# A change to a kernel

A Trainium2 kernel in Tile for eight cores. Each change is traced through the code before it is run; then its result is given, and at the end why.

## The inputs

From the reference program:

~~~python
D_MODEL = 2048
BATCH = 1
SEQ = 128
DEPTH = 1
DEC_BATCH = 1
DEC_SEQ = 512
PAST_LEN = 256
GRID_W = 64
HEAD_DIM = 128
ATTN_WIDTH = D_MODEL // 2
NA_HEADS = ATTN_WIDTH // HEAD_DIM
POOL_WIDTH = D_MODEL - ATTN_WIDTH
POOL_GROUPS = 4
POOL_GROUP_WIDTH = POOL_WIDTH // POOL_GROUPS
POOL_WINDOWS = (2, 4, 8, 16)
MIX_WIDTH = ATTN_WIDTH + POOL_WIDTH
IN_WIDTH = 3 * ATTN_WIDTH + POOL_WIDTH
WIN_R_MAX = 8
WIN_C = 16
STRIP_C = 2 * WIN_C
Q_BLOCK = 128
D_FF = ((8 * D_MODEL + 3 * 256 - 1) // (3 * 256)) * 256
EPS = 1e-6
NEG = -1e30
kernel_name = "hybrid_natten_poolmix_flow_step"
_drawn_inputs = setup_float32
def setup_float32(seed: int = 0) -> dict:
    key = jax.random.key(0)
    ks = jax.random.split(key, 24)
    f32 = jnp.float32
    def nrm(k, shape, scale):
        return jax.random.normal(k, shape, f32) * scale
    def gain(k, shape):
        return 1.0 + 0.05 * jax.random.normal(k, shape, f32)
    return {
        "x_prompt": nrm(ks[0], (BATCH, SEQ, D_MODEL), 1.0),
        "x_sample": nrm(ks[1], (DEC_BATCH, DEC_SEQ, D_MODEL), 1.0),
        "cache_k": nrm(ks[2], (DEC_BATCH, DEPTH, PAST_LEN, NA_HEADS, HEAD_DIM), 1.0),
        "cache_v": nrm(ks[3], (DEC_BATCH, DEPTH, PAST_LEN, NA_HEADS, HEAD_DIM), 1.0),
        "c": nrm(ks[4], (DEC_BATCH, D_MODEL), 1.0),
        "c_ctx": nrm(ks[5], (D_MODEL,), 1.0),
        "w_ada": nrm(ks[6], (DEPTH, D_MODEL, 6 * D_MODEL), 0.5 * D_MODEL ** -0.5),
        "b_ada": nrm(ks[7], (DEPTH, 6 * D_MODEL), 0.02),
        "norm1_g": gain(ks[8], (DEPTH, D_MODEL)),
        "w_in": nrm(ks[9], (DEPTH, D_MODEL, IN_WIDTH), D_MODEL ** -0.5),
        "q_norm_g": gain(ks[10], (DEPTH, HEAD_DIM)),
        "k_norm_g": gain(ks[11], (DEPTH, HEAD_DIM)),
        "rpb": nrm(ks[12], (DEPTH, NA_HEADS, 2 * WIN_R_MAX - 1, 2 * WIN_C - 1), 0.1),
        "w_pool": nrm(ks[13], (DEPTH, POOL_GROUPS, POOL_GROUP_WIDTH, POOL_GROUP_WIDTH), POOL_GROUP_WIDTH ** -0.5),
        "pool_scale": gain(ks[14], (DEPTH, POOL_WIDTH)),
        "out_norm_attn_g": gain(ks[15], (DEPTH, ATTN_WIDTH)),
        "out_norm_pool_g": gain(ks[16], (DEPTH, POOL_WIDTH)),
        "w_out": nrm(ks[17], (DEPTH, MIX_WIDTH, D_MODEL), MIX_WIDTH ** -0.5),
        "norm2_g": gain(ks[18], (DEPTH, D_MODEL)),
        "w_gate": nrm(ks[19], (DEPTH, D_MODEL, D_FF), D_MODEL ** -0.5),
        "w_up": nrm(ks[20], (DEPTH, D_MODEL, D_FF), D_MODEL ** -0.5),
        "w_down": nrm(ks[21], (DEPTH, D_FF, D_MODEL), D_FF ** -0.5),
    }
def setup_float32(seed=0):
    import zlib
    import numpy as np
    out = dict(_drawn_inputs(seed))
    spreads = {}
    factors = {'q_norm_g': 7.568,
     'rpb': 7.637,
     'pool_scale': 5.6,
     'out_norm_attn_g': 5.533,
     'out_norm_pool_g': 5.673,
     'norm2_g': 4.224}
    for name, (base, spread) in spreads.items():
        noise = np.random.default_rng([zlib.crc32(name.encode()), seed]).standard_normal(out[name].shape)
        drawn = base * np.exp(spread * noise) if base else spread * noise
        out[name] = __import__('jax').numpy.asarray(drawn.astype(out[name].dtype))
    for name, factor in factors.items():
        out[name] = (out[name] * factor).astype(out[name].dtype)
    return out
def setup_inputs():
    return {k: jnp.asarray(v).astype(jnp.bfloat16) for k, v in setup_float32(0).items()}
~~~

## The kernel

This version passes the check below.

~~~python
import numpy as np
import ml_dtypes
import concourse.bass as bass
import concourse.tile as tile
from concourse import mybir
BF = mybir.dt.bfloat16
F32 = mybir.dt.float32
AF = mybir.ActivationFunctionType
OP = mybir.AluOpType
AX = mybir.AxisListType
GROUPS = [list(range(8))]
EIGHT = ("core_a", "core_b", "hbm")
K = 1024
EPS = 1e-6
P2 = 48 * K
PH = 69 * K
P3 = 90 * K
P4 = 122 * K
P5 = 147 * K
KEYT = {0: [0, 1], 1: [0, 1, 2], 2: [1, 2, 3], 3: [2, 3]}
CHUNKS = ([4, 0, 1], [2, 3])
def input_shard_spec():
    return {
        "cache_k": (None, None, None, EIGHT, None),
        "cache_v": (None, None, None, EIGHT, None),
        "rpb": (None, EIGHT, None, None),
        "w_pool": (None, ("core_a", "core_b"), None, "hbm"),
        "pool_scale": (None, EIGHT),
        "out_norm_attn_g": (None, EIGHT),
        "out_norm_pool_g": (None, EIGHT),
        "w_out": (None, None, EIGHT),
        "norm2_g": (None, EIGHT),
        "w_gate": (None, None, EIGHT),
        "w_up": (None, None, EIGHT),
        "w_down": (None, None, EIGHT),
    }
def _bf(a):
    return np.ascontiguousarray(a).astype(ml_dtypes.bfloat16)
def _raw_pos():
    cb, r, c = np.meshgrid(np.arange(4), np.arange(8), np.arange(16), indexing="ij")
    return (r * 64 + cb * 16 + c).reshape(-1)
def _band(length, w):
    t = np.arange(length)
    lo = np.clip(t - w // 2, 0, length)
    hi = np.clip(t + w // 2, 0, length)
    m = np.zeros((length, length), np.float64)
    for i in range(length):
        m[lo[i]:hi[i], i] = 1.0 / (hi[i] - lo[i])
    return m - np.eye(length)
def _band_table():
    raw = _raw_pos()
    rows = []
    for core in range(8):
        w = (2, 4, 8, 16)[core // 2]
        s = _band(512, w)[np.ix_(raw, raw)].reshape(4, 128, 512)
        p = _band(128, w)
        rows.append(np.concatenate([s[0], s[1], s[2], s[3], p], axis=1))
    return _bf(np.stack(rows))
def _mask_tables():
    mask = []
    for qb in range(4):
        for kt in KEYT[qb]:
            qc = qb * 16 + np.arange(16)[:, None]
            kc = kt * 16 + np.arange(16)[None, :]
            qs = np.clip(qc - 8, 0, 48)
            mask.append(np.where((kc >= qs) & (kc < qs + 16), 0.0, -1e30))
    return _bf(np.tile(np.concatenate(mask, axis=1), (8, 1)))
def kernel(tc: tile.TileContext, ins: dict, outs: list) -> None:
    nc = tc.nc
    V, S, G, PE, SP = nc.vector, nc.scalar, nc.gpsimd, nc.tensor, nc.sync
    consts_np = _bf(np.concatenate([np.eye(128), np.eye(128)[::-1]], axis=1))
    mask_c = nc.inline_tensor(_mask_tables(), name="c_mask")
    consts = nc.inline_tensor(consts_np, name="c_all")
    band_c = nc.inline_tensor(_band_table(), name="c_band")
    zero_c = nc.inline_tensor(_bf(np.zeros((1, 512))), name="c_zero")
    rpb_pad = nc.dram_tensor("rpb_pad", [1, 512], BF)
    row_t = [nc.dram_tensor("row_g%d" % i, [2, 256], F32) for i in (1, 2)]
    row_d = [r[:] for r in row_t]
    with (
        tc.sbuf_pool(name="arena", bufs=1) as ar,
        tc.sbuf_pool(name="keep", bufs=1) as kp,
        tc.psum_pool(name="psum", bufs=1) as pp,
    ):
        def at(off, shape, dt, name, bufs=1):
            return ar.tile(shape, dt, name=name, tag=name, offset=off, bufs=bufs)
        def small(shape, dt, name, bufs=1):
            return kp.tile(shape, dt, name=name, tag=name, bufs=bufs)
        def ps_big():
            return pp.tile([128, 1024], F32, name="ps_s", tag="s", bufs=2)
        def ps_po():
            return pp.tile([128, 512], F32, name="ps_po", tag="po", bufs=1)
        def ps_fill():
            return pp.tile([128, 512], F32, name="ps_fill", tag="fill", bufs=2)
        def ps_tp(shape=(128, 1024), dt=BF):
            return pp.tile(list(shape), dt, name="ps_tp", tag="tp", bufs=1)
        def gather(dst, src, stream):
            dst, src = dst.bitcast(F32), src.bitcast(F32)
            with tc.collective(replica_groups=GROUPS, shared_outs=[dst], sems=1, stream=stream) as cc:
                inc = cc.remote_dma_broadcast_einops(
                    dst, src, remote_sem=cc.sems[0], repeat="R p f -> S p R f")
                cc.wait_inc(cc.sems[0], inc, acquire=[dst])
                return cc.last_trigger
        last = {}
        def after(inst, prior):
            tc.add_manual_dep(inst.ins, prior.ins.name, mybir.DependencyInfo(
                mybir.DependencyClass.NoSync, mybir.DependencyReason.DATA), reason="engine order")
        def chain(it):
            if last.get("chain"):
                after(it, last["pe"])
            last["pe"] = it
            return it
        def mm(*a, **kw):
            return chain(PE.matmul(*a, **kw))
        def tr(*a):
            return chain(PE.transpose(*a))
        S.preload_act_table_set("natural_log_exp_and_others")
        vecA = small([48, 128], BF, "vecA")
        S.dma_start(vecA[0:16, :], ins["c"][:].rearrange("o (k p) -> (o k) p", p=128))
        S.dma_start(vecA[16:32, :], ins["c_ctx"][:].rearrange("(k p) -> k p", p=128))
        cst = small([128, 256], BF, "cst")
        G.dma_start(cst[:], consts[:])
        ident = cst[:, 0:128]
        jrev = cst[:, 128:256]
        G.dma_start(vecA[32:48, :], ins["norm1_g"][:].rearrange("o (k p) -> (o k) p", p=128))
        pid = nc.partition_id()
        x80 = at(P4, [80, 2048], BF, "x80")
        SP.dma_start(x80[0:64, :], ins["x_sample"][0][bass.ds(pid * 64, 64), :])
        SP.dma_start(x80[64:80, :], ins["x_prompt"][0][bass.ds(pid * 16, 16), :])
        def rsqrt(ap, late=False):
            if late:
                G.tensor_scalar(ap, ap, EPS, None, OP.add)
                last["pow"] = G.tensor_tensor(ap, ap, mhalf[0:ap.shape[0], 0:ap.shape[1]], OP.pow)
            else:
                S.activation(ap, ap, AF.Ln, bias=eps[0:ap.shape[0], 0:1])
                S.activation(ap, ap, AF.Exp, scale=-0.5)
        eps = small([128, 1], F32, "eps")
        V.memset(eps[:], EPS)
        mhalf = small([128, 4], F32, "mhalf")
        V.memset(mhalf[:], -0.5)
        onesb = small([128, 128], BF, "onesb")
        V.memset(onesb[:], 1.0)
        ones1 = small([128, 1], BF, "ones1")
        V.memset(ones1[:], 1.0)
        wada = ins["w_ada"][:].rearrange("o (k p) n -> (o p) k n", p=128)
        ada = {}
        def load_ada(j, half=None):
            if j not in ada:
                ada[j] = at(P3, [128, 16, 256], BF, "ada", bufs=4)
            for h in (0, 1) if half is None else (half,):
                it = SP.dma_start(
                    ada[j][:, h * 8:h * 8 + 8, :], wada[:, h * 8:h * 8 + 8, bass.ds(pid * 256 + j * 2048, 256)])
            return it
        load_ada(1)
        load_ada(0)
        rp = rpb_pad[:]
        G.dma_start(rp, zero_c[:])
        vecB = small([12, 128], BF, "vecB")
        vecC = small([7, 128], BF, "vecC")
        G.dma_start(
            vecB[0:12, :],
            ins["b_ada"][:].rearrange("o (j r t p) -> (o j) r t p", j=6, r=8, t=2)[:, bass.ds(pid, 1), :, :],
        )
        G.dma_start(vecC[0:2, :], ins["norm2_g"][:].rearrange("o (t p) -> (o t) p", p=128))
        mk = small([128, 160], BF, "mk")
        G.dma_start(mk[:], mask_c[:])
        for i, n in enumerate(["out_norm_attn_g", "pool_scale", "out_norm_pool_g", "q_norm_g", "k_norm_g"]):
            G.dma_start(vecC[2 + i:3 + i, :], ins[n][:])
        winu = ins["w_in"][:].rearrange("o (k p) n -> (o p) k n", p=128)
        w_qkv = at(P2, [128, 16, 384], BF, "w_qkv")
        w_u = at(P2 + 12 * K, [128, 16, 256], BF, "w_u")
        winq = ins["w_in"][:].rearrange("o (k p) (j n) -> (o p) k j n", p=128, j=4)
        def load_qkv(a, b):
            for j in range(3):
                SP.dma_start(w_qkv[:, a:b, j * 128:(j + 1) * 128],
                             winq[:, a:b, j, bass.ds(pid * 128, 128)])
        def gate(ap, src, eng=None):
            s3 = src.unsqueeze(2).to_broadcast(list(ap.shape)) if len(ap.shape) == 3 else src
            (V if eng is None else eng).tensor_copy(ap, s3)
        load_qkv(0, 2)
        SP.dma_start(rp[:, 16:16 + 465], ins["rpb"][:].rearrange("o h a b -> (o h) (a b)"))
        ptA = ps_tp((128, 48))
        tr(ptA[:, 0:32], vecA[0:32, :], cst[0:32, 0:32])
        cT = small([128, 48], F32, "cT")
        V.tensor_copy(cT[:, 0:32], ptA[:, 0:32])
        ce = small([128, 32], F32, "ce")
        V.tensor_scalar(ce[:], cT[:, 0:32], -80.0, None, OP.max)
        S.activation(ce[:], ce[:], AF.Exp, scale=-1.0)
        V.tensor_scalar(ce[:], ce[:], 1.0, None, OP.add)
        V.reciprocal(ce[:], ce[:])
        sc = small([128, 16, 2], BF, "sc")
        V.tensor_tensor(
            sc[:].rearrange("p k c -> p c k"),
            ce[:].rearrange("p (c k) -> p c k", c=2),
            cT[:, 0:32].rearrange("p (c k) -> p c k", c=2),
            OP.mult,
        )
        xn = at(P4 + 4 * K, [80, 2048], BF, "xn")
        r1 = small([80, 1], F32, "r1")
        S.activation(xn[:], x80[:], AF.Square, scale=2048.0 ** -0.5, accum_out=r1[:])
        rsqrt(r1[:])
        V.tensor_scalar(xn[:], x80[:], r1[:, 0:1], None, OP.mult)
        payA = at(P4 + 10 * K + 768, [128, 16, 48], BF, "payA")
        payB = at(P4 + 9 * K + 512, [128, 514], BF, "payB")
        payBv = payB[:, 0:512].rearrange("p (k f) -> p k f", f=32)
        for half in range(2):
            tp = ps_tp() if half == 0 else pp.tile([128, 1024], BF, name="ps_fb", tag="fill", bufs=2)
            for kk in range(8):
                k = half * 8 + kk
                tr(tp[:, kk * 80:(kk + 1) * 80], xn[:, k * 128:(k + 1) * 128], cst[0:80, 0:80])
            tv = tp[:, 0:640].rearrange("p (k f) -> p k f", f=80)
            ks = slice(half * 8, half * 8 + 8)
            V.tensor_copy(payA[:, ks, 0:32], tv[:, :, 0:32])
            S.activation(payA[:, ks, 32:48], tv[:, :, 64:80], AF.Copy)
            V.tensor_copy(payBv[:, ks, :], tv[:, :, 32:64])
        hA = at(P4 + 12 * K + 512, [128, 8, 768], BF, "hA")
        hB = at(P4, [128, 8, 514], BF, "hB")
        hM = at(PH, [128, 16, 640], BF, "hM")
        gather(hA[:], payA[:].rearrange("p k f -> p (k f)"), "xA")
        ptB = ps_tp((128, 64))
        tr(ptB[:, 0:12], vecB[:], cst[0:12, 0:12])
        tr(ptB[:, 16:64], vecA[:], cst[0:48, 0:48])
        vb = small([128, 19], F32, "vb")
        V.tensor_copy(vb[:, 0:12], ptB[:, 0:12])
        V.tensor_copy(cT[:, 32:48], ptB[:, 48:64])
        adaS = small([128, 6, 2, 2], F32, "adaS")
        def ada_mm(*js, ps=None, prior=None, pe_prior=None):
            ps = ps_fill() if ps is None else ps
            for j in js:
                for t in range(2):
                    for k in range(16):
                        it = mm(ps[:, 4 * j + 2 * t:4 * j + 2 * t + 2], lhsT=ada[j][:, k, t * 128:(t + 1) * 128],
                                       rhs=sc[:, k, :], start=k == 0, stop=k == 15)
                        if pe_prior is not None:
                            after(it, pe_prior)
            a, n = min(js), len(js)
            it = V.tensor_tensor(
                adaS[:, a:a + n, :, :].rearrange("p j t c -> p (j t) c"),
                ps[:, 4 * a:4 * (a + n)].rearrange("p (q c) -> p q c", c=2),
                vb[:, 2 * a:2 * (a + n)].unsqueeze(2).to_broadcast([128, 2 * n, 2]), OP.add)
            if prior is not None:
                after(it, prior)
        ada_mm(1, 0)
        ev1 = small([128, 8, 8], F32, "ev1")
        gather(ev1[:], adaS[:, 0:2, :, :].rearrange("p j t c -> p (j t c)"), "e1")
        wt = small([128, 128], BF, "junk", bufs=2)
        V.tensor_scalar(wt[:], ident, adaS[:, 0, 0, 0:1], None, OP.mult)
        warm = ps_po()
        for i in range(12):
            mm(warm[:, 0:256], lhsT=wt[:], rhs=cst[:], start=True, stop=True)
        ptC = ps_tp((128, 8))
        tr(ptC[:, 0:7], vecC[:], cst[0:7, 0:7])
        V.tensor_copy(vb[:, 12:19], ptC[:, 0:7])
        qs = small([128, 1], F32, "qs")
        V.scalar_tensor_tensor(qs[:], vb[:, 17:18], 128.0 ** -0.5, vb[:, 18:19], OP.mult, OP.mult)
        psop = small([128, 1], F32, "psop")
        psr = small([128, 1], F32, "psr")
        V.tensor_scalar(psr[:], vb[:, 15:16], 1.0 / 32, None, OP.mult)
        V.tensor_tensor(psop[:], vb[:, 15:16], vb[:, 16:17], OP.mult)
        s1 = small([128, 2, 16], F32, "s1")
        for c in range(2):
            V.scalar_tensor_tensor(
                s1[:, c, :].rearrange("p (r t) -> p r t", t=2),
                ev1[:, :, 4 + c:8:2], 1.0,
                cT[:, 32:48].rearrange("p (r t) -> p r t", t=2), OP.add, OP.mult)
        gate(w_qkv[0:1, 2:16, 0:384:128], adaS[0:1, 0, 0, 0:1])
        for (a, b) in ((2, 4), (4, 8), (8, 12), (12, 16)):
            load_qkv(a, b)
        hA4 = hA[:].rearrange("p r (k f) -> p r k f", f=48)
        hB4 = hB[:, :, 0:512].rearrange("p r (k f) -> p r k f", f=32)
        def modulate(dst, src, k, cnd, eng):
            scl = s1[:, cnd, k:k + 1]
            sft = ev1[:, k // 2, (k % 2) * 2 + cnd:(k % 2) * 2 + cnd + 1]
            if eng is V:
                last["V"] = V.tensor_scalar(dst, src, scl, sft, OP.mult, OP.add)
            else:
                last["S"] = S.activation(dst, src, AF.Identity, scale=scl, bias=sft)
        def modulate_pair(src4, k, t0, eng):
            modulate(hM[:, k, t0 * 128:t0 * 128 + 256].rearrange("p (b r c) -> p b r c", b=2, c=16),
                     src4[:, :, k, 0:32].rearrange("p r (b c) -> p b r c", b=2), k, 0, eng)
        def hview(t, k):
            return hM[:, k, t * 128:(t + 1) * 128]
        qT = at(P5 + 20 * K, [128, 5, 128], BF, "qT")
        kT = at(P5 + 20 * K + 1280, [128, 5, 128], BF, "kT")
        vt = at(P5 + 20 * K + 2560, [128, 5, 128], BF, "vt")
        PG = [(4,), (0, 1), (2, 3)]
        pay_p = [small([128, 130 * len(g)], BF, "pay_p%d" % i) for i, g in enumerate(PG)]
        pay_kv = small([128, 258], BF, "pay_kv")
        def qkv_post(t, ps):
            junk = small([128, 128], BF, "junk", bufs=2)
            st = small([128, 2], F32, "st", bufs=2)
            i0 = S.activation(junk[:], ps[:, 0:128], AF.Square, scale=128.0 ** -0.5, accum_out=st[:, 0:1])
            after(i0, last["S"])
            S.activation(junk[:], ps[:, 128:256], AF.Square, scale=128.0 ** -0.5, accum_out=st[:, 1:2])
            rsqrt(st[:])
            qk = at(P5 + 24 * K, [128, 256], BF, "qk", bufs=2)
            i1 = V.tensor_tensor(qk[:].rearrange("p (j f) -> p j f", j=2),
                                 ps[:, 0:256].rearrange("p (j f) -> p j f", j=2),
                                 st[:].unsqueeze(2).to_broadcast([128, 2, 128]), OP.mult)
            after(i1, last["V"])
            S.activation(vt[:, t, :], ps[:, 256:384], AF.Copy)
            tp = ps_tp()
            tr(tp[:, 0:128], qk[:, 0:128], ident)
            tr(tp[:, 128:256], qk[:, 128:256], ident)
            V.tensor_copy(qT[:, t, :], tp[:, 0:128])
            V.tensor_scalar(kT[:, t, :], tp[:, 128:256], qs[:, 0:1], None, OP.mult)
            if t == 4:
                V.tensor_tensor(pay_kv[:, 0:128], qk[:, 128:256], kgb[:], OP.mult)
                V.tensor_copy(pay_kv[:, 128:256], vt[:, 4, :])
        pqs = ps_big()
        pq = {4: pqs[:, 0:512], 0: pqs[:, 512:1024], 1: ps_po()}
        for k in range(16):
            modulate(hM[:, k, 512:640].rearrange("p (r c) -> p r c", c=16), hA4[:, :, k, 32:48], k, 1, S)
            modulate_pair(hA4, k, 0, V)
            if k == 14:
                V.tensor_copy(payB[:, 512:514], hM[:, 14, 0:2])
                gather(hB[:], payB[:], "xB")
            for t in (4, 0, 1):
                mm(pq[t][:, 0:384], lhsT=hview(t, k), rhs=w_qkv[:, k, :], start=k == 0, stop=k == 15)
        for k in range(16):
            modulate_pair(hB4, k, 2, V if k % 3 < 2 else S)
        chunk = at(P5 + 27 * K, [128, 265], BF, "chunk")
        kgb = small([128, 128], BF, "kgb")
        kg_ap = ins["k_norm_g"][:]
        gate(w_u[0:1, 0:16:8, 0:1], hM[0:1, 15, 0:1])
        for h in range(2):
            SP.dma_start(
                w_u[:, 8 * h:8 * h + 8, :],
                winu[:, 8 * h:8 * h + 8, bass.ds((pid // 2) * 256 + 3072, 256)],
            )
        gate(kgb[0:1, 0:1], hM[0:1, 15, 0:1])
        SP.dma_start(kgb[:], bass.AP(kg_ap.tensor, 0, [[0, 128], [1, 128]]))
        ck = at(P5 + 28 * K, [128, 2, 128], BF, "ck")
        gate(ck[0:1, 0, 0:1], hM[0:1, 15, 0:1])
        SP.dma_start(ck[:], ins["cache_k"][:].rearrange("a b (t p) h d -> (a b p) t (h d)", p=128))
        wp = small([128, 2, 128], BF, "wp")
        gate(wp[0:1, 0, 0:1], hM[0:1, 15, 0:1])
        SP.dma_start(wp[:], ins["w_pool"][:].rearrange("a b (t p) e -> (a b p) t e", p=128))
        cv = at(P5 + 28 * K + 512, [128, 2, 128], BF, "cv")
        gate(cv[0:1, 0, 0:1], hM[0:1, 15, 0:1])
        SP.dma_start(cv[:], ins["cache_v"][:].rearrange("a b (t p) h d -> (a b p) t (h d)", p=128))
        SP.dma_start(chunk[:], bass.AP(rp.tensor, 0, [[31, 8], [1, 16], [1, 265]]))
        load_ada(2)
        band = at(P5 + 8 * K, [128, 2176], BF, "band")
        SP.dma_start(band[:], band_c[:][bass.ds(pid, 1), :, :].rearrange("o p f -> (o p) f"))
        load_ada(4)
        load_ada(3)
        wg = at(0, [128, 16, 704], BF, "wg")
        gsrc = ins["w_gate"][:].rearrange("o (k p) n -> (o p) k n", p=128)
        gate(wg[0:1, 0, 0:1], hM[0:1, 15, 0:1])
        SP.dma_start(wg[:, 0:8, 0:256], gsrc[:, 0:8, 0:256])
        w_out = at(P5, [128, 16, 256], BF, "w_out")
        xs = small([128, 5, 256], BF, "xs")
        xs_view = ins["x_sample"][0].rearrange("(r c) d -> r c d", c=64)
        gate(w_out[0:1, 0, 0:1], hM[0:1, 15, 0:1])
        def load_late():
            row_store(0, 2)
            order = [last["row"]]
            order.append(SP.dma_start(w_out[:], ins["w_out"][:].rearrange("o (k p) n -> (o p) k n", p=128)))
            for t in (4, 0, 1):
                if t == 4:
                    order.append(SP.dma_start(xs[:, t, :], ins["x_prompt"][0][:, bass.ds(pid * 256, 256)]))
                else:
                    order.append(load_xs(t))
            order.append(row_load(0))
            for a, b in zip(order, order[1:]):
                after(b, a)
        def load_xs(t):
            return SP.dma_start(xs[:, t, :], xs_view[:, t * 16:(t + 1) * 16, bass.ds(pid * 256, 256)])
        pqB = ps_big()
        pq2 = {2: pqB[:, 0:512], 3: pqB[:, 512:1024]}
        for t in (4, 0, 1):
            qkv_post(t, pq[t])
        wuT = at(P4, [128, 2, 2048], BF, "wuT")
        w_c = at(P4 + 10 * K + 512, [128, 16, 128], BF, "w_c")
        def wu_T(g, k0):
            tp = pp.tile([128, 1024], BF, name="ps_fb", tag="fill", bufs=2)
            for c in range(2):
                for kk in range(4):
                    it = tr(tp[:, (c * 4 + kk) * 128:(c * 4 + kk + 1) * 128],
                                      w_u[:, 4 * g + kk, c * 128:(c + 1) * 128], ident)
                    if c == 0 and kk == 0:
                        after(it, last["PE", k0])
            src = tp[:].rearrange("p (c f) -> p c f", c=2)
            if g % 2 == 0:
                V.tensor_copy(wuT[:, :, 512 * g:512 * g + 512], src)
            else:
                S.activation(wuT[:, :, 512 * g:512 * g + 512], src, AF.Copy)
            return it
        def make_wc(g):
            ps = ps_fill()
            for kk in range(4):
                k = 4 * g + kk
                for c in range(2):
                    mm(ps[:, kk * 128:(kk + 1) * 128], lhsT=wuT[:, c, k * 128:(k + 1) * 128],
                              rhs=wp[:, c, :], start=c == 0, stop=c == 1)
            dst = w_c[:, 4 * g:4 * g + 4, :].rearrange("p k f -> p (k f)")
            if g % 2 == 0:
                S.activation(dst, ps[:], AF.Copy)
            else:
                V.tensor_copy(dst, ps[:])
        bm = {}
        def make_bias(t):
            kts = KEYT[t]
            nk = len(kts)
            nloc = nk * 128
            bm[t] = at(44 * K, [128, 640], BF, "bm", bufs=3)
            b0 = 16 + (kts[0] - t) * 16
            c3, m3 = chunk[:], mk[:]
            o = 16 * sum(len(KEYT[q]) for q in range(t))
            G.tensor_tensor(
                bm[t][:, 0:nloc].rearrange("p (a b c) -> p a b c", a=nk, b=8),
                bass.AP(c3.tensor, c3.offset + b0, [list(c3.ap[0]), [16, nk], [31, 8], [1, 16]]),
                bass.AP(m3.tensor, m3.offset + o, [list(m3.ap[0]), [16, nk], [0, 8], [1, 16]]), OP.add)
            G.memset(bm[t][:, nloc:nloc + 256], 0.0)
        for k in range(16):
            if k == 6:
                pc = ps_fill()
                after(mm(pc[:, 0:265], lhsT=jrev, rhs=chunk[:], start=True, stop=True), last["PE", 5])
                after(V.tensor_copy(chunk[:], pc[:, 0:265]), last["V"])
                for t in (0, 1, 2):
                    make_bias(t)
            for t in (2, 3):
                it = mm(pq2[t][:, 0:384], lhsT=hview(t, k), rhs=w_qkv[:, k, :], start=k == 0, stop=k == 15)
                if ("T", k) in last and t == 2:
                    after(it, last["T", k])
                last["PE", k] = it
            if k in (7, 9, 12, 14):
                last["T", k + 1] = wu_T((7, 9, 12, 14).index(k), k)
        ckT = at(P5 + 29 * K, [128, 256], BF, "ckT")
        tpc = ps_tp()
        for i in range(2):
            tr(tpc[:, i * 128:(i + 1) * 128], ck[:, i, :], ident)
        V.tensor_scalar(ckT[:], tpc[:, 0:256], vb[:, 17:18], 128.0 ** -0.5, OP.mult, OP.mult)
        for t in (2, 3):
            qkv_post(t, pq2[t])
        wu = at(22 * K, [128, 16, 704], BF, "wu")
        usrc = ins["w_up"][:].rearrange("o (k p) n -> (o p) k n", p=128)
        def load_gu(a, b, src=None, which=(0, 1)):
            for (w, d) in [((wg, gsrc), (wu, usrc))[i] for i in which]:
                if src is not None:
                    gate(w[0:1, 0, a:a + src.shape[-1]], src)
                SP.dma_start(w[:, :, a:b], d[:, :, a:b])
        rowg = small([128, 2, 2, 256], F32, "rowg")
        def row_store(gi, j):
            for c in range(2):
                last["row"] = SP.dma_start(row_d[gi][c:c + 1, :].rearrange("o (t p) -> (o p) t", p=128), adaS[:, j, :, c])
        def row_load(gi):
            return SP.dma_start(rowg[:, gi, :, :].rearrange("p c f -> p (c f)"),
                                bass.AP(row_d[gi].tensor, 0, [[0, 128], [1, 512]]))
        pay_a = {t: small([128, 130], BF, "pay_a%d" % t) for t in (4, 0, 1)}
        pay_a1 = small([128, 260], BF, "pay_a1x")
        def attention(t):
            for _ in attention_steps(t):
                pass
        def attention_steps(t, order=()):
            order = dict(order)
            def step(n, inst):
                if n in order:
                    after(inst, last[order[n]])
            ps = ps_big()
            if t == 4:
                nloc, n = 128, 128
                mm(ps[:, 0:128], lhsT=qT[:, 4, :], rhs=kT[:, 4, :], start=True, stop=True)
            else:
                kts = KEYT[t]
                nk = len(kts)
                nloc = nk * 128
                n = nloc + 256
                first = mm(ps[:, 0:nloc], lhsT=qT[:, t, :],
                           rhs=kT[:, kts[0]:kts[0] + nk, :], start=True, stop=True)
                step(0, first)
                if nk == 2:
                    mm(ps[:, nloc:nloc + 256], lhsT=qT[:, t, :], rhs=ckT[:], start=True, stop=True)
                else:
                    for i in range(2):
                        mm(ps[:, nloc + i * 128:nloc + (i + 1) * 128], lhsT=qT[:, t, :],
                                  rhs=ckT[:, i * 128:(i + 1) * 128], start=True, stop=True)
            if t in (2, 3):
                yield
            nm = small([128, 2], F32, "nm", bufs=2)
            if t == 4:
                it = V.tensor_reduce(nm[:, 0:1], ps[:, 0:n], AX.X, OP.max, negate=True)
            else:
                it = V.tensor_tensor_reduce(ps[:, 0:n], ps[:, 0:n], bm[t][:, 0:n], -1.0, 3.0e38,
                                            OP.add, OP.min, nm[:, 0:1])
            if t in (2, 3):
                after(it, last["vseq"])
                last["vseq"] = it
            p = at(P5 + 15 * K, [128, 640], BF, "p", bufs=2)
            ex = S.activation(p[:, 0:n], ps[:, 0:n], AF.Exp, bias=nm[:, 0:1], scale=1.0 if t == 4 else -1.0,
                              accum_out=nm[:, 1:2])
            if t in (2, 3):
                after(ex, last["sseq"])
            yield
            it = V.reciprocal(nm[:, 1:2], nm[:, 1:2])
            if t in (2, 3):
                after(it, last["vseq"])
            it = V.tensor_scalar(p[:, 0:n], p[:, 0:n], nm[:, 1:2], None, OP.mult)
            if t in (2, 3):
                last["vseq"] = it
                yield
            tp = ps_tp()
            nt = n // 128
            for i in range(nt):
                it = tr(tp[:, i * 128:(i + 1) * 128], p[:, i * 128:(i + 1) * 128], ident)
                if i == 0:
                    step(1, it)
            pT = at(P5 + 17 * K + 512, [128, 640], BF, "pT", bufs=2)
            it = V.tensor_copy(pT[:, 0:n], tp[:, 0:n])
            if t in (2, 3):
                after(it, last["vseq"])
                last["vseq"] = it
            yield
            po = ps_po()
            for i in range(nt):
                if i * 128 < nloc:
                    vv = vt[:, 4 if t == 4 else KEYT[t][i], :]
                else:
                    vv = cv[:, i - nloc // 128, :]
                it = mm(po[:, 0:128], lhsT=vv, rhs=pT[:, i * 128:(i + 1) * 128],
                               start=i == 0, stop=i == nt - 1)
                if i == 0:
                    step(2, it)
            ch = 0 if t in CHUNKS[0] else 1
            i = CHUNKS[ch].index(t)
            pay = pay_a1 if ch else pay_a[t]
            po_ = i * 128 if ch else 0
            S.activation(pay[:, po_:po_ + 128], po[:, 0:128], AF.Copy, scale=vb[:, 14:15])
            sq = small([128, 128], BF, "sq", bufs=2)
            S.activation(sq[:], po[:, 0:128], AF.Square, scale=1.0 / 32)
            yield
            pst = po[:, 256:512]
            step(3, mm(pst[:, 0:1], lhsT=sq[:], rhs=ones1[:], start=True, stop=True))
            so = 256 + 2 * i if ch else 128
            it = V.tensor_copy(pay[:, so:so + 2].bitcast(F32), pst[:, 0:1])
            if t in (2, 3):
                last["vseq"] = it
        eva = [at(P4 + 14 * K + 512, [128, 3, 8, 130], BF, "eva0"), at(P4 + 20 * K + 768, [128, 8, 260], BF, "eva1")]
        evp = [at(P4, [128, 8, 130], BF, "evp0"), at(P4 + 2080, [128, 8, 260], BF, "evp1"),
               at(P4 + 6240, [128, 8, 260], BF, "evp2")]
        y0 = at(P5 + 12 * K + 512, [128, 5, 128], BF, "y0")
        def y_tile(t):
            ps = ps_fill()
            for k in range(16):
                last["y"] = mm(ps[:, 0:128], lhsT=hview(t, k), rhs=w_c[:, k, :], start=k == 0, stop=k == 15)
            S.activation(y0[:, t, :], ps[:, 0:128], AF.Copy)
        def send_att(t):
            gather(eva[0][:, CHUNKS[0].index(t)], pay_a[t][:], "e2a%d" % t)
        NEIGH = {0: (0, 1, 3), 1: (0, 1, 2), 2: (1, 3, 2), 3: (0, 3, 2)}
        sqp = at(P5 + 25 * K, [128, 640], BF, "sqp")
        def pool(g):
            toks = PG[g]
            n = len(toks) * 128
            ps = ps_fill() if g else ps_big()
            for i, t in enumerate(toks):
                dst = ps[:, i * 128:(i + 1) * 128]
                if t == 4:
                    mm(dst, lhsT=y0[:, 4, :], rhs=band[:, 2048:2176], start=True, stop=True)
                else:
                    for j, s in enumerate(NEIGH[t]):
                        last["pool"] = mm(dst, lhsT=y0[:, s, :], rhs=band[:, s * 512 + t * 128:s * 512 + (t + 1) * 128],
                                  start=j == 0, stop=j == 2)
            pay = pay_p[g]
            o = (0, 128, 384)[g]
            S.activation(sqp[:, o:o + n], ps[:, 0:n], AF.Square, scale=psr[:, 0:1])
            V.tensor_scalar(pay[:, 0:n], ps[:, 0:n], psop[:, 0:1], None, OP.mult)
            yield
            if g == 0:
                pst, c0 = ps, 512
            else:
                if g == 1:
                    last["pst"] = ps_po()
                pst, c0 = last["pst"], 2 * g
            for i in range(len(toks)):
                mm(pst[:, c0 + i:c0 + 1 + i], lhsT=sqp[:, o + i * 128:o + (i + 1) * 128], rhs=ones1[:],
                          start=True, stop=True)
            V.tensor_copy(pay[:, n:n + 2 * len(toks)].bitcast(F32), pst[:, c0:c0 + len(toks)])
            if g < 2:
                gather(evp[g][:], pay[:], "e2p%d" % g)
            yield
        attention(4)
        send_att(4)
        attention(0)
        send_att(0)
        make_bias(3)
        for g in range(4):
            make_wc(g)
        attention(1)
        send_att(1)
        y_tile(4)
        ada_mm(2)
        load_late()
        pl = [pool(g) for g in range(3)]
        y_tile(0)
        next(pl[0])
        y_tile(1)
        next(pl[0])
        y_tile(3)
        y_tile(2)
        next(pl[1])
        next(pl[2])
        last["chain"] = True
        att2, att3 = attention_steps(2), attention_steps(3)
        next(att2)
        next(pl[1])
        x1 = small([128, 5, 256], F32, "x1")
        pay3 = {t: small([128, 260], BF, "pay3_%d" % t) for t in (4, 0, 1, 2, 3)}
        ev3 = [at(P2, [128, 3, 8, 260], BF, "ev3a"), at(P2 + 12 * K + 512, [128, 2, 8, 260], BF, "ev3b")]
        def vseq(inst):
            if "vseq" in last:
                after(inst, last["vseq"])
            last["vseq"] = inst
        def rms(*evs, late=False):
            rr = small([128, 4], F32, "rr", bufs=3)
            n = 0
            for ev in evs:
                vseq(V.tensor_reduce(rr[:, n:n + ev.shape[1]], ev, AX.X, OP.add))
                n += ev.shape[1]
            rsqrt(rr[:, 0:n], late=late)
            return rr
        def rank_sums(ev):
            return ev.bitcast(F32).rearrange("p r t -> p t r")
        def attn_tile(ch, i, rA):
            t = CHUNKS[ch][i]
            ps = ps_big() if t == 4 else ps_fill()
            for r in range(8):
                last["am", t] = mm(ps[:, 0:256], lhsT=eva[0][:, i, r, 0:128] if ch == 0 else eva[1][:, r, i * 128:(i + 1) * 128],
                                          rhs=w_out[:, r, :], start=r == 0, stop=r == 7)
            ta = small([128, 256], F32, "ta", bufs=2)
            vseq(V.scalar_tensor_tensor(ta[:], ps[:, 0:256], rA, rowg[:, 0, int(t == 4), :],
                                        OP.mult, OP.mult))
            vseq(V.tensor_tensor(x1[:, t, :], ta[:], xs[:, t, :], OP.add))
        def pool_tile(ch, i, rP):
            return pool_tile_b(ch, i, *pool_tile_a(ch, i, rP))
        def pool_tile_a(ch, i, rP):
            t = CHUNKS[ch][i]
            cnd = int(t == 4)
            g, j = {4: (0, 0), 0: (1, 0), 1: (1, 1), 2: (2, 0), 3: (2, 1)}[t]
            ps = ps_big() if t == 0 else ps_fill()
            for r in range(8):
                last["pm", t] = mm(ps[:, 0:256], lhsT=evp[g][:, r, j * 128:(j + 1) * 128],
                                          rhs=w_out[:, 8 + r, :], start=r == 0, stop=r == 7)
            tb = at(P4 + 10 * K + 512, [128, 256], F32, "tb", bufs=3)
            vseq(V.scalar_tensor_tensor(tb[:], ps[:, 0:256], rP, rowg[:, 0, cnd, :], OP.mult, OP.mult))
            x1b = small([128, 256], BF, "x1b", bufs=2)
            vseq(V.tensor_tensor(x1b[:], tb[:], x1[:, t, :], OP.add))
            return tb, x1b
        def pool_tile_b(ch, i, tb, x1b):
            t = CHUNKS[ch][i]
            cnd = int(t == 4)
            tp = ps_tp() if t != 3 else pp.tile([128, 1024], BF, name="ps_po", tag="po", bufs=1)
            for dt_ in range(2):
                tr(tp[:, dt_ * 128:(dt_ + 1) * 128], x1b[:, dt_ * 128:(dt_ + 1) * 128], ident)
            junk2 = small([128, 256], BF, "junk2", bufs=2)
            S.activation(junk2[:], x1b[:], AF.Square, scale=2048.0 ** -0.5,
                         accum_out=pay3[t][:, 258:260].bitcast(F32))
            S.activation(pay3[t][:, 0:128], tp[:, 0:128], AF.Copy, scale=s2[:, 0, cnd:cnd + 1])
            last["sseq"] = S.activation(pay3[t][:, 129:257], tp[:, 128:256], AF.Copy, scale=s2[:, 1, cnd:cnd + 1])
            last["e3"] = gather(ev3[ch][:, i], pay3[t][:], "e3%d" % t)
            return t, tb
        def add_pool(pairs):
            for t, tb in pairs:
                after(V.tensor_tensor(x1[:, t, :], tb[:], x1[:, t, :], OP.add), last["vseq"])
        def att_sums(a, b):
            return eva[0][:, a:b, :, 128:130].bitcast(F32).rearrange("p t r o -> p t (r o)")
        r4 = rms(att_sums(0, 1), rank_sums(evp[0][:, :, 128:130]))
        attn_tile(0, 0, r4[:, 0:1])
        next(pl[2])
        gate(wg[0:1, 8, 0:1], pay_p[2][0:1, 258:259])
        SP.dma_start(wg[:, 8:16, 0:256], gsrc[:, 8:16, 0:256])
        gate(xs[0:1, 2:4, 0:1], pay_p[2][0:1, 258:260])
        load_xs(2)
        load_xs(3)
        tile4 = pool_tile_a(0, 0, r4[:, 1:2])
        rr0 = rms(att_sums(1, 3), rank_sums(evp[1][:, :, 256:260]))
        ada_mm(4, 3, prior=last["vseq"], pe_prior=last["pm", 4])
        s2 = small([128, 2, 2], F32, "s2")
        for t in range(2):
            V.tensor_scalar(s2[:, t, :], adaS[:, 4, t, :], 1.0, vb[:, 12 + t:13 + t], OP.add, OP.mult)
        for t in (1, 2, 3):
            V.memset(pay3[t][:, 128:258:129], 0.0)
        for t, cnd in ((4, 1), (0, 0)):
            V.tensor_copy(pay3[t][:, 128:258:129], adaS[:, 3, :, cnd])
        done = [pool_tile_b(0, 0, *tile4)]
        attn_tile(0, 1, rr0[:, 0:1])
        gate(wu[0:1, 0, 0:1], x1[0:1, 0, 0:1])
        SP.dma_start(wu[:, 0:8, 0:256], usrc[:, 0:8, 0:256])
        tile0 = pool_tile_a(0, 1, rr0[:, 2:3])
        attn_tile(0, 2, rr0[:, 1:2])
        done.append(pool_tile_b(0, 1, *tile0))
        tile1 = pool_tile_a(0, 2, rr0[:, 3:4])
        next(att3)
        ps01 = [ps_fill(), ps_fill()]
        def gate_mm(i, ft):
            for k in range(16):
                mm(ps01[ft][:, i * 129:(i + 1) * 129], lhsT=wg[:, k, ft * 128:(ft + 1) * 128],
                   rhs=ev3[0][:, i, k // 2, (k % 2) * 129:(k % 2) * 129 + 129],
                   start=k == 0, stop=k == 15)
        gate_mm(0, 0)
        done.append(pool_tile_b(0, 2, *tile1))
        next(att2)
        gate(wu[0:1, 8, 0:2], pay3[1][0:1, 255:257])
        SP.dma_start(wu[:, 8:16, 0:256], usrc[:, 8:16, 0:256])
        load_gu(256, 704, pay3[1][0:1, 255:257])
        gate_mm(0, 1)
        next(att2)
        gate_mm(1, 0)
        next(att3)
        gate_mm(1, 1)
        next(att2)
        next(att3)
        gate_mm(2, 0)
        next(att2)
        next(att3)
        gate_mm(2, 1)
        next(att2, None)
        wd = at(P3, [128, 8, 6, 256], BF, "wd")
        def second_chunk():
            rr1 = rms(rank_sums(eva[1][:, :, 256:260]), rank_sums(evp[2][:, :, 256:260]), late=True)
            for i in range(2):
                attn_tile(1, i, rr1[:, i:i + 1])
            yield
            parts = [pool_tile_a(1, i, rr1[:, 2 + i:3 + i]) for i in range(2)]
            yield
            add_pool([pool_tile_b(1, i, *parts[i]) for i in range(2)])
            ev_kv = at(P4 + 20 * K, [128, 8, 258], BF, "ev_kv")
            V.tensor_copy(pay_kv[:, 256:258], pay3[3][:, 0:2])
            after(gather(ev_kv[:], pay_kv[:], "ekv"), last["e3"])
            SP.dma_start(outs[2][0, 0].rearrange("t h d -> t (h d)"), ev_kv[:, :, 0:128])
            SP.dma_start(outs[3][0, 0].rearrange("t h d -> t (h d)"), ev_kv[:, :, 128:256])
            yield
        def load_wd():
            dsrc = ins["w_down"][:].rearrange("o (r f) n -> (o r) f n", r=8)
            gate(wd[0:1, :, 0:6:5, 0:1].rearrange("p r t n -> p r (t n)"), ev3[1][0:1, 1, 7, 258:260].bitcast(F32))
            for r in range(8):
                SP.dma_start(wd[:, r, 0:5, :], dsrc[r, 0:640, :].rearrange("(t p) n -> p t n", p=128))
            for h in range(2):
                SP.dma_start(wd[64 * h:64 * h + 64, h:8:2, 5, :],
                             dsrc[h:8:2, 640:704, :].rearrange("r p n -> p r n"))
        second = second_chunk()
        aw = [at(P5 + 19 * K, [128, 6, 384], BF, "awA"), at(P5 + 24 * K, [128, 6, 256], BF, "awB")]
        arv = [
            [at(PH, [128, 8, 3, 384], BF, "arA0"), at(P5, [128, 8, 3, 384], BF, "arA1")],
            [at(P4, [128, 8, 3, 256], BF, "arB0"), at(P4 + 12 * K + 256, [128, 8, 3, 256], BF, "arB1")],
        ]
        bgu = small([128, 6, 2, 2], F32, "bgu")
        FT = ([0, 1, 2], [3, 4, 5])
        def token_rms(ch, mark=None):
            nt = len(CHUNKS[ch])
            r2 = small([128, 3], F32, "r2", bufs=2)
            red = V.tensor_reduce(
                r2[:, 0:nt], ev3[ch][:, :, :, 258:260].bitcast(F32).rearrange("p i r o -> p i (r o)"),
                AX.X, OP.add)
            after(red, mark if ch == 1 else last["vseq"])
            last["r2"] = red
            if ch == 1:
                load_wd()
            rsqrt(r2[:, 0:nt], late=ch == 1)
            rh = small([128, 3], BF, "rh", bufs=2)
            V.tensor_copy(rh[:, 0:nt], r2[:, 0:nt])
            r2h = small([128, 3], F32, "r2h", bufs=2)
            V.tensor_copy(r2h[:, 0:nt], rh[:, 0:nt])
            r2l = small([128, 3], F32, "r2l", bufs=2)
            V.tensor_tensor(r2l[:, 0:nt], r2[:, 0:nt], r2h[:, 0:nt], OP.subtract)
            return r2h, r2l
        for ch, toks in enumerate(CHUNKS):
            last["chain"] = ch == 0
            nt = len(toks)
            n = nt * 128
            w1 = 129 if ch == 0 else 128
            W = nt * w1
            r2h, r2l = token_rms(0) if ch == 0 else r2s
            rb = None
            for grp in range(2):
                for slot, ft in enumerate(FT[grp]):
                    early = ch == 0 and ft < 2
                    held = ch == 0 and ft == 3
                    ps = held_ps if held else ps_big()
                    m = 64 if ft == 5 else 128
                    if ft == 5:
                        if ch == 0:
                            wh = at(44 * K, [128, 16, 128], BF, "wh")
                            after(V.tensor_copy(wh[:, :, 0:64], wg[:, :, 640:704]), mark0[0])
                            after(S.activation(wh[:, :, 64:128], wu[:, :, 640:704], AF.Copy), mark0[1])
                        for k in range(16):
                            last["gu", 5] = mm(
                                      ps[:, 0:W], lhsT=wh[:, k, :],
                                      rhs=ev3[ch][:, :, k // 2, (k % 2) * 129:(k % 2) * 129 + w1],
                                      start=k == 0, stop=k == 15)
                        gp, up = ps[0:64, 0:512], ps[64:128, 0:512]
                    else:
                        for (wt, o2) in ((wg, 0), (wu, 512))[int(early or held):]:
                            for k in range(16):
                                last["gu", ft] = mm(
                                    ps[:, o2:o2 + W], lhsT=wt[:, k, ft * 128:(ft + 1) * 128],
                                    rhs=ev3[ch][:, :, k // 2, (k % 2) * 129:(k % 2) * 129 + w1],
                                    start=k == 0, stop=k == 15)
                            if ch == 0 and o2 == 0 and ft == 2:
                                held_ps = ps_big()
                                for k in range(16):
                                    mm(held_ps[:, 0:W], lhsT=wg[:, k, 384:512],
                                       rhs=ev3[ch][:, :, k // 2, (k % 2) * 129:(k % 2) * 129 + w1],
                                       start=k == 0, stop=k == 15)
                                next(second)
                        gp, up = (ps01[ft] if early else ps)[:, 0:512], ps[:, 512:1024]
                    if rb is None:
                        pr = ps_tp((128, 512), F32)
                        for i in range(nt):
                            for j, rr in enumerate((r2h, r2l)):
                                dg = small([128, 128], BF, "dg", bufs=6)
                                V.tensor_scalar(dg[:], ident, rr[:, i:i + 1], None, OP.mult)
                                mm(pr[:, i * 128:(i + 1) * 128], lhsT=onesb[:], rhs=dg[:], start=j == 0, stop=j == 1)
                        rb = at(P5 + 27 * K, [128, 384], F32, "rb", bufs=2)
                        S.activation(rb[:, 0:n], pr[:, 0:n], AF.Copy)
                    rbu = rb[64:128, :] if ft == 5 else rb
                    if ch == 0 and ft == 5:
                        r2s = token_rms(1, mark)
                    if ch == 0:
                        it = V.tensor_copy(bgu[0:m, ft, 0, :], gp[:, 128:258:129])
                        if ft in (2, 3):
                            after(it, last["vseq"])
                        if ft == 5:
                            after(it, last["r2"])
                        V.tensor_copy(bgu[0:m, ft, 1, :], up[:, 128:258:129])
                    g1 = at(P3 + 24 * K, [128, 384], F32, "g1", bufs=2)
                    u1 = at(P3 + 27 * K, [128, 384], F32, "u1", bufs=2)
                    sg = at(P3 + 30 * K, [128, 384], BF, "sg", bufs=2)
                    for (d1, src, rr) in ((g1, gp, rb[0:m, 0:n]), (u1, up, rbu[:, 0:n])):
                        V.tensor_tensor(d1[0:m, 0:n].rearrange("p (i f) -> p i f", i=nt),
                                        src[:, 0:W].rearrange("p (i f) -> p i f", i=nt)[:, :, 0:128],
                                        rr.rearrange("p (i f) -> p i f", i=nt), OP.mult)
                    spans = ((0, 128, 0), (128, 384, 1)) if ch == 0 else ((0, 256, 1),)
                    for (a, b, cnd) in spans:
                        sa = S.activation(sg[0:m, a:b], g1[0:m, a:b], AF.Silu, bias=bgu[0:m, ft, 0, cnd:cnd + 1])
                        stt = V.scalar_tensor_tensor(
                            aw[ch][0:m, ft, a:b],
                            u1[0:m, a:b], bgu[0:m, ft, 1, cnd:cnd + 1], sg[0:m, a:b], OP.add, OP.mult)
                    if ch == 0 and ft == 0:
                        gather(evp[2][:], pay_p[2][:], "e2p2")
                        next(att3)
                    if ch == 0 and ft == 1:
                        next(att3, None)
                        add_pool(done)
                        gather(eva[1][:], pay_a1[:], "e2b")
                        ada[5] = at(P3 + 8 * K, [128, 16, 256], BF, "ada5")
                        gate(ada[5][0:1, 0:16:8, 0], aw[0][0:1, 1, 382:384])
                        load_ada(5)
                    if ch == 0 and ft in (2, 3):
                        next(second)
                    if ft == 5:
                        V.tensor_copy(aw[ch][64:128, 5, 0:n], aw[ch][0:64, 5, 0:n])
                    if ch == 0 and ft == 4:
                        mark = stt
                    if ch == 0 and ft == 3:
                        ada_mm(5)
                        row_store(1, 5)
                        row_load(1)
                    if ch == 0 and ft == 2:
                        mark0 = (stt, sa)
                dst = arv[ch][grp]
                trig = gather(dst[:].rearrange("p r t f -> p r (t f)"),
                              aw[ch][:, 3 * grp:3 * grp + 3, :].rearrange("p t f -> p (t f)"), "e4%d%d" % (ch, grp))
                if ch == 0 and grp == 0:
                    after(trig, last["pow"])
        nt_last = len(CHUNKS[1]) - 1
        ys_view = outs[1][0].rearrange("(r c) d -> r c d", c=64)
        for ch, toks in enumerate(CHUNKS):
            for i, t in enumerate(toks):
                cnd = 1 if t == 4 else 0
                final = ch == 1 and i == nt_last
                halves = ((0, 192), (192, 256)) if final else ((0, 256),)
                if not final:
                    fo = small([128, 256], BF, "fo", bufs=2)
                fin = at((ch * 3 + i) * 4 * K, [128, 8, 256], BF, "fin%d" % t)
                if t == 4:
                    dst3 = outs[0][0].rearrange("t (r f) -> t r f", r=8)
                else:
                    dst3 = ys_view[:, t * 16:(t + 1) * 16, :].rearrange("r c (q f) -> r c q f", q=8)
                for hi, (a, b) in enumerate(halves):
                    pd = ps_po() if (3 * ch + i + hi) % 2 == 0 else ps_fill()
                    pd2 = ps_big()
                    w = b - a
                    tok = slice(i * 128, (i + 1) * 128)
                    for r in range(8):
                        h = r % 2
                        it = mm((pd, pd2)[h][:, 0:w], lhsT=arv[ch][1][64 * h:64 * h + 64, r, 2, tok],
                                       rhs=wd[64 * h:64 * h + 64, r, 5, a:b], start=r < 2, stop=h == 1 and r == 7)
                        if ch == 0 and r == 0:
                            after(it, last["gu", 5])
                    tz = small([128, 256], F32, "ta", bufs=2)
                    V.tensor_tensor(tz[:, a:b], pd2[:, 0:w], rowg[:, 1, cnd, a:b], OP.mult)
                    V.tensor_tensor(x1[:, t, a:b], x1[:, t, a:b], tz[:, a:b], OP.add)
                    for ft in range(5):
                        for r in range(8):
                            mm(pd[:, 0:w], lhsT=arv[ch][ft // 3][:, r, ft % 3, tok],
                                      rhs=wd[:, r, ft, a:b], start=False, stop=ft == 4 and r == 7)
                    ty = small([128, 256], F32, "ta", bufs=2)
                    V.tensor_tensor(ty[:, a:b], pd[:, 0:b - a], rowg[:, 1, cnd, a:b], OP.mult)
                    if final:
                        foh, finh = small([128, 256], BF, "fo", bufs=2)[:, 0:b - a], fin[:, :, a:b]
                    else:
                        foh, finh = fo[:], fin[:]
                    V.tensor_tensor(foh, ty[:, a:b], x1[:, t, a:b], OP.add)
                    gather(finh, foh, "e5%d%d" % (t, hi))
                SP.dma_start(dst3, fin[:])
~~~

## The check

Each version is built for the chip and then run in the instruction-level simulator with its race detector on. The run must end, and the outputs must be finite and agree with the reference within bounds. A version can fail by a data race, a semaphore race, a deadlock, NaN or inf, wrong values, a read of memory that it has not written, or a refusal by the build. The simulator fills memory that was never written with NaN and refuses most reads of bytes that still belong to an earlier tile. Tile gives a tile its slot at its first write; tiles of one tag take their slots in the order in which the code first writes them, while other ready work may be reordered; a deadlock over slots is found when the kernel is built.

## Change 1, to the kernel above

~~~diff
--- before.py
+++ after.py
@@ -579,6 +579,8 @@
                 gather(evp[g][:], pay[:], "e2p%d" % g)
             yield
         attention(4)
+        ada_mm(2)
+        load_late()
         send_att(4)
         attention(0)
         send_att(0)
@@ -588,8 +590,6 @@
         attention(1)
         send_att(1)
         y_tile(4)
-        ada_mm(2)
-        load_late()
         pl = [pool(g) for g in range(3)]
         y_tile(0)
         next(pl[0])
@@ -666,9 +666,9 @@
         r4 = rms(att_sums(0, 1), rank_sums(evp[0][:, :, 128:130]))
         attn_tile(0, 0, r4[:, 0:1])
         next(pl[2])
-        gate(wg[0:1, 8, 0:1], pay_p[2][0:1, 258:259])
+        gate(wg[0:1, 8, 0:1], pay_p[2][0:1, 258:260].bitcast(F32))
         SP.dma_start(wg[:, 8:16, 0:256], gsrc[:, 8:16, 0:256])
-        gate(xs[0:1, 2:4, 0:1], pay_p[2][0:1, 258:260])
+        gate(xs[0:1, 2:4, 0:1], pay_p[2][0:1, 256:260].bitcast(F32))
         load_xs(2)
         load_xs(3)
         tile4 = pool_tile_a(0, 0, r4[:, 1:2])
@@ -836,6 +836,7 @@
                             aw[ch][0:m, ft, a:b],
                             u1[0:m, a:b], bgu[0:m, ft, 1, cnd:cnd + 1], sg[0:m, a:b], OP.add, OP.mult)
                     if ch == 0 and ft == 0:
+                        after(V.tensor_copy(pay_p[2][:, 256:260].bitcast(F32), pay_p[2][:, 256:260].bitcast(F32)), last["vseq"])
                         gather(evp[2][:], pay_p[2][:], "e2p2")
                         next(att3)
                     if ch == 0 and ft == 1:
~~~

### Trace

1. The hunks.
 - Hunk 1 moves `ada_mm(2)` and `load_late()` from after `y_tile(4)` to after `attention(4)`, before `send_att(4)`. It touches PSUM tag "fill", `adaS[:, 2]`, `row_d[0]`, `w_out`, `xs[:, 4/0/1]`, `rowg[:, 0]` and the SP queue.
 - Hunk 2 changes the sources of two gates to fp32 views: `pay_p[2][0:1, 258:260]` for `wg`, and `pay_p[2][0:1, 256:260]` for `xs`.
 - Hunk 3 adds a VectorE copy of `pay_p[2][:, 256:260]` as fp32 onto itself, placed after `last["vseq"]` and before `gather(evp[2][:], pay_p[2][:], "e2p2")`.

2. Are the inputs of the moved `ada_mm(2)` written by then? It reads `ada[2]`, loaded by `load_ada(2)` on SP well before the attention block. It also reads `sc`, and `vb[:, 4:6]`, written by `V.tensor_copy(vb[:, 0:12], ptB[:, 0:12])`. All stand earlier in the code under the same names. The result goes to `adaS[:, 2]`, which nothing else writes.

3. Can tag "fill" with two slots lock? The earlier users are four `ps_fb` tiles and `pc`, each drained by its own copy. The new order is `ada_mm(2)`, then the four `make_wc` tiles, then `y_tile(4)`. `ada_mm(2)` waits only for the `ada[2]` DMA and its evacuation is one VectorE add. None of its inputs comes from `make_wc` or a gather, so the slot always comes free.

4. Is the manual PE chain disturbed? `chain` adds an edge only under `last.get("chain")`, first set True after `next(pl[2])`. At the new place the call only updates `last["pe"]`. By the time chaining begins, `y_tile` and pool matmuls have overwritten that key, so the first chained edge starts from the same kind of predecessor as before.

5. The SP side of `load_late`. The order list is `last["row"]` (c=1 store), the `w_out` DMA, `xs` 4, 0, 1, then `row_load(0)`; every edge points forward in code. The stores wait for `adaS[:, 2]`, hence for `ada[2]`, issued earlier on SP. `load_ada(3)`, the fifth tile in four "ada" slots, waits for `ada[1]`, read long ago by `ada_mm(1, 0)`. Nothing on this path waits for a later SP instruction, so there is no loop.

6. Does an earlier `w_out` DMA hit live bytes? It covers P5 to P5+8K. `band` starts at P5+8K, and `y0`, `p`, `pT`, `qT` lie higher. The tile took its slot at `gate(w_out[0:1, 0, 0:1], hM[0:1, 15, 0:1])`, before the moved place, so only the time of the fill changes. `xs` and `rowg` are keep tiles with bufs=1 and a single allocation each. `row_load(0)` still follows `row_store(0, 2)` in code on the same DRAM tensor.

7. Shapes in hunk 2. `pay_p[2]` is 130*2 = 260 columns, so n = 256. `wg[0:1, 8, 0:1]` is [1, 1]; columns 258:260 as fp32 are [1, 1]. `xs[0:1, 2:4, 0:1]` is [1, 2, 1]; 256:260 as fp32 are [1, 2], and `unsqueeze(2)` gives [1, 2, 1]. Byte offsets 516 and 512 are multiples of 4, meeting the element-alignment rule that the Trainium skill's SBUF page states. Both are SBUF copies with a cast, legal on VectorE.

8. Are those bytes written? The `next(pl[2])` directly above runs `V.tensor_copy(pay[:, n:n+2 * len(toks)].bitcast(F32), ...)`, which writes 256:260 on all partitions. The values are finite sums of squares, and the gated cells are overwritten by the DMAs that follow.

9. Is the self copy harmful? The Trainium skill's VectorE page warns of an output that partially overlaps its input in the two-port modes. Here the ranges are identical: two fp32 elements, each port rewriting the element it read. The bytes stay as they were. The gates' reads come earlier on VectorE, and the gather reads afterwards as a tracked read-after-write.

10. Can the edge to `last["vseq"]` close a cycle? At ch 0, ft 0 that key holds att2's last statistic copy, set during `next(att2, None)`, before the loop. It needs att2's PE work, which needs `ev3[0]` and nothing from `evp[2]`. `evp[2]` is first read in `second_chunk`, started at ft 2. `last["pow"]` and the "e400" trigger come after that, so every edge still runs forward.

11. Forecast: no fault found. The riskiest new access is the self copy on `pay_p[2]`; exact aliasing and the following `gather(evp[2][:], pay_p[2][:], "e2p2")`, ordered by tracking, close it. How the scheduler reorders the collectives is not printed, but no dependency runs backward. The version should pass with equal values.

Verdict before the run: it passes the check (chance of passing: 90 in 100).

### Result

The version passed the check.

## Why change 1 passed

A near version produced NaN or inf:

~~~text
concourse.bass_interp.WorkerFailure: Worker process crashed during simulation: 2 (exit code 1), 3 (exit code 1), 4 (exit code 1), 5 (exit code 1), 6 (exit code 1), 7 (exit code 1)
Worker 2 raised bass_rust.NonfiniteError: pay_p2_327 has 1 nan elements, 0.390625%
(The other workers' errors are in this exception's `raised`, and on stderr.)
~~~

From that version to this one:

~~~diff
--- before.py
+++ after.py
@@ -667,7 +667,7 @@
         attn_tile(0, 0, r4[:, 0:1])
         next(pl[2])
-        gate(wg[0:1, 8, 0:1], pay_p[2][0:1, 258:259])
+        gate(wg[0:1, 8, 0:1], pay_p[2][0:1, 258:260].bitcast(F32))
         SP.dma_start(wg[:, 8:16, 0:256], gsrc[:, 8:16, 0:256])
-        gate(xs[0:1, 2:4, 0:1], pay_p[2][0:1, 258:260])
+        gate(xs[0:1, 2:4, 0:1], pay_p[2][0:1, 256:260].bitcast(F32))
         load_xs(2)
         load_xs(3)
@@ -837,5 +837,5 @@
                             u1[0:m, a:b], bgu[0:m, ft, 1, cnd:cnd + 1], sg[0:m, a:b], OP.add, OP.mult)
                     if ch == 0 and ft == 0:
-                        after(V.tensor_copy(pay_p[2][:, 258:260], pay_p[2][:, 258:260]), last["vseq"])
+                        after(V.tensor_copy(pay_p[2][:, 256:260].bitcast(F32), pay_p[2][:, 256:260].bitcast(F32)), last["vseq"])
                         gather(evp[2][:], pay_p[2][:], "e2p2")
                         next(att3)
~~~

The easiest place to break was the data type of the added self copy. `pay_p[2]` is a BF tile, but its columns 256:260 hold two fp32 statistics per partition, written through `pay[:, n:n+2 * len(toks)].bitcast(F32)`. Read as bf16, column 258 is the low half of an fp32 mantissa. Its bits are arbitrary and can have the bf16 exponent field all ones, a NaN, although the fp32 number is finite.

The near version copied `pay_p[2][:, 258:260]` onto itself without a view: 128 partitions times 2 columns is 256 elements, and 1 of 256 is the reported 0.390625%. The gates touch partition 0 only, one or two elements, so that fraction points to the self copy. The passing version copies `pay_p[2][:, 256:260].bitcast(F32)`, so each element is a whole finite sum.

The rule comes from the message (the run stops on a nonfinite element of `pay_p2_327`) and from the code's fp32 packing. The kernel before change 1 also has raw bf16 gates at `pay_p[2][0:1, 258:259]` and `258:260`. They read one partition, whose bits were evidently no NaN for these inputs; no line guards them. The change gives both gates fp32 views.

On a chip. No chip run of this version is shown, and a pass in the simulator leaves that open.

The trace in hindsight. The pass was forecast, but its main reason was incomplete. Step 8 came nearest: it traced the fp32 write of 256:260 and called the values finite. It did not say that a raw bf16 read of those bytes may be NaN, and step 11 named aliasing as the risk instead.

Step 3 is false in "The earlier users are four `ps_fb` tiles and `pc`": the code before the attention block has five `ps_fb` tiles under "fill" (one in the `payA` loop, four from `wu_T`), plus the `ps_fill` of `ada_mm(1, 0)` and `pc`, seven in all. All are drained, so its conclusion stands.

The result settles the open scheduling doubt of step 11: the moved `ada_mm(2)` and `load_late()` and the new edge built and ran without deadlock.

To carry over. When a change adds or alters a copy that reads packed bytes of a bf16 tile, check which dtype wrote them: a `bitcast(F32)` view on whole fp32 pairs reads finite fp32 statistics as finite numbers, whereas their low halves can read as bf16 NaN in the simulator.
